# A change to a kernel

A Trainium2 kernel in raw Bass. Each change is traced through the code before it is run; then its result is given, and at the end why.

## The inputs

From the reference program:

~~~python
D_MODEL = 1024
BATCH = 1
SEQ = 1024
DEPTH = 1
HG_HEADS = 4
HG_DK = 128
HG_DV = 128
HG_WIDTH = HG_HEADS * HG_DK
HG_CHUNK = 64
DA_HEADS = 4
DA_HEAD = 64
DA_VDIM = 2 * DA_HEAD
DA_QK_WIDTH = DA_HEADS * 2 * DA_HEAD
DA_WIDTH = DA_HEADS * DA_VDIM
Q_BLOCK = 128
ROPE_THETA = 10000.0
N_GROUPS = 4
EXPERTS_PER_GROUP = 8
N_EXPERTS = N_GROUPS * EXPERTS_PER_GROUP
TOP_K = 2
D_FF_EXPERT = 512
MOE_BLOCK = 128
EPS = 1e-6
IN_COLS = 4 * HG_WIDTH + 2 * DA_QK_WIDTH + DA_WIDTH + 2 * D_MODEL
HEAD_DIM = 64
MIX_WIDTH = D_MODEL
A_HEADS = (MIX_WIDTH // 2) // HEAD_DIM
A_KV_HEADS = 2
A_GROUP = A_HEADS // A_KV_HEADS
B_HEADS = (MIX_WIDTH // 2) // HEAD_DIM
WINDOW = 128
BLOCK = 128
D_FF = 4 * D_MODEL
A_Q_W = A_HEADS * HEAD_DIM
A_KV_W = A_KV_HEADS * HEAD_DIM
B_W = B_HEADS * HEAD_DIM
IN_SPLITS = tuple(np.cumsum([A_Q_W, A_KV_W, A_KV_W, B_W, B_W, B_W]).tolist())
IN_WIDTH = A_Q_W + 2 * A_KV_W + 3 * B_W + B_HEADS
_drawn_inputs = setup_inputs
def setup_inputs(seed=0):
    out = dict(first_inputs(seed))
    for name, value in second_inputs(seed + 1).items():
        if name != "x":
            out[name + "_2"] = value
    return out
def setup_inputs(seed=0):
    import zlib
    import numpy as np
    out = dict(_drawn_inputs(seed))
    spreads = {}
    factors = {'hg_out_norm': 3.116,
     'b_router_group': 3.491,
     'attn_norm_g_2': 5.658,
     'q_norm_a_2': 8.0,
     'k_norm_a_2': 8.0,
     'sink_logits_2': 193.978,
     'q_norm_b_2': 8.0,
     'k_norm_b_2': 8.0,
     'mlp_norm_g_2': 3.506}
    for name, (base, spread) in spreads.items():
        noise = np.random.default_rng([zlib.crc32(name.encode()), seed]).standard_normal(out[name].shape)
        drawn = base * np.exp(spread * noise) if base else spread * noise
        out[name] = __import__('jax').numpy.asarray(drawn.astype(out[name].dtype))
    for name, factor in factors.items():
        out[name] = (out[name] * factor).astype(out[name].dtype)
    return out
~~~

## The kernel

This version passes the check below. Parts that the changes do not touch are left out, as marked.

~~~python
from contextlib import ExitStack
import math
import numpy as np
import concourse.bass as bass
import concourse.mybir as mybir
from concourse.alu_op_type import AluOpType as ALU
ACT = mybir.ActivationFunctionType
AX = mybir.AxisListType
F32, F32R, BF16, I32 = mybir.dt.float32, mybir.dt.float32r, mybir.dt.bfloat16, mybir.dt.int32
P = 128
S, D = 1024, 1024
NT, ND = S // P, D // P
N = 512
# ... lines 14 to 26 left out
HD, AH, AKV, BH = 64, 8, 2, 8
# ... lines 28 to 30 left out
RING = 4
def chain(eng, sem):
    n = [0]
    def done(ins):
        n[0] += 1
        ins.then_inc(sem, 1)
        return n[0]
    def then(ins):
        eng.wait_ge(sem, done(ins))
# ... lines 40 to 53 left out
class Env:
    def __init__(self, nc, ctx, dram):
        self.nc, self.ctx, self.d, self.nsem = nc, ctx, dram, 0
        base = (nc.sbuf_base + 31) // 32 * 32
        ctx.enter_context(nc.sbuf_tensor("arena", [P, 207 * KB // 4], F32))
        self.mem = Mem(nc, base)
        self.pair = [ctx.enter_context(nc.psum_tensor(f"banks{i}", [P, 2 * N], F32)) for i in range(4)]
        self.bank = [self.pair[i // 2][:, i % 2 * N:i % 2 * N + N] for i in range(8)]
# ... lines 62 to 73 left out
    def sem(self, name):
        self.nsem += 1
        self.sems.append(self.nc.alloc_semaphore(name=f"{name}_{self.nsem}"))
        return self.sems[-1]
# ... lines 78 to 86 left out
        self.sync, self.scalar, self.vector, self.tensor, self.ready = sync, scalar, vector, tensor, ready
class FirstColumns:
    BETWEEN = 3
    def __init__(self, v, w, cols, gain, raw_kb, hi_kb, lo_kb, gain_kb, small_kb, ready, free, link_name):
        at, sem = v.mem.at, v.sem
        self.v, self.w, self.gain, self.cols, self.ready, self.free = v, w, gain, cols, ready, free
# ... lines 93 to 101 left out
        self.link = sem(link_name)
# ... lines 103 to 159 left out
    def multiply(self, pe, t):
        rows_ = slice(t * P, (t + 1) * P)
        hi, lo, out = self.v.act_hi, self.v.act_lo, self.v.bank[t % 2][:, :]
        pe.wait_ge(self.act_lo_done, 2 * t + 2)
        if t >= 2:
            pe.wait_ge(self.free, t - 1)
        for k in range(ND):
            if t == 0:
                pe.wait_ge(self.lo_done, k + 1)
            pe.matmul(out, hi[:, k, rows_], self.hi[:, k, :], start=(k == 0), stop=False)
            pe.matmul(out, hi[:, k, rows_], self.lo[:, k, :], start=False, stop=False)
            mm = pe.matmul(out, lo[:, k, rows_], self.hi[:, k, :], start=False, stop=(k == ND - 1))
            if k == (self.BETWEEN if t else self.BETWEEN_FIRST) and t + 1 < NT:
                self.turn(pe, t + 1)
        mm.then_inc(self.ready, 1)
# ... lines 175 to 233 left out
class FirstOfBlock2(FirstColumns):
    SPARE = (38, 10)
    XS, SLOTS, BETWEEN_FIRST = 3, 3, FirstColumns.BETWEEN
    def __init__(self, v):
# ... lines 238 to 242 left out
        self.added, self.second_in = v.sem("added"), v.sem("second_row_in")
# ... lines 244 to 247 left out
    def sync(self, sp):
# ... lines 249 to 251 left out
        for t in range(1, NT):
            if t >= self.SLOTS:
                sp.wait_ge(self.added, t - self.SLOTS + 1)
            sp.dma_start(self.y[t % self.SLOTS][:, :, :], rows_of[t, :, 0:TOPK, :]).then_inc(self.rows_in[t], 16)
    def square(self, act, t):
        act.wait_ge(self.added, t + 1)
# ... lines 258 to 276 left out
    def vector(self, dve):
        _, then = chain(dve, self.link)
        def add(t):
            x = self.v.xres[:, t, :]
            for k in range(TOPK):
                dve.wait_ge(self.second_in if t == 0 and k else self.rows_in[t], 16)
                ins = dve.scalar_tensor_tensor(out=x, in0=self.y_row(t, k), scalar=self.v.e_w[:, k, t:t + 1], in1=x, op0=ALU.mult, op1=ALU.add)
                if k == 0:
                    then(ins)
            ins.then_inc(self.added, 1)
# ... lines 287 to 296 left out
    def __init__(self, kind, parts, cols, act, k, first, last, b0=0):
        self.kind, self.parts, self.cols, self.act, self.k = kind, parts, cols, act, k
        self.first, self.last, self.b0 = first, last, b0
        self.after = None
        self.units = NT if kind == "nat" else 2 * (cols // P)
class Ring:
    def __init__(self, v):
        self.v = v
        self.landed = [v.sem(f"w_landed{i}") for i in range(RING)]
# ... lines 306 to 321 left out
class LastColumns:
    XS = 4
    def __init__(self, v, w, gain, act, raw_kb, hi_kb, lo_kb, gain_kb, junk_kb, xs_kb, start, free, freed):
        at, sem = v.mem.at, v.sem
# ... lines 326 to 334 left out
        self.out_done, self.added, self.squared = sem("last_out"), sem("last_added"), sem("last_squared")
# ... lines 336 to 351 left out
    def multiply(self, pe, t):
        hi, lo = self.act
        rows_ = slice(t * P, (t + 1) * P)
        out = self.v.bank[t % 2][:, :]
        if t < 2:
            pe.wait_ge(self.free, self.freed + t + 1)
        else:
            pe.wait_ge(self.added, t - 1)
        for k in range(ND):
            if t == 0:
                pe.wait_ge(self.lo_done, k + 1)
            pe.matmul(out, hi[:, k, rows_], self.hi[:, k, :], start=(k == 0), stop=False)
            pe.matmul(out, hi[:, k, rows_], self.lo[:, k, :], start=False, stop=False)
            mm = pe.matmul(out, lo[:, k, rows_], self.hi[:, k, :], start=False, stop=(k == ND - 1))
        mm.then_inc(self.out_done, 1)
    def add(self, dve, t):
        dve.wait_ge(self.out_done, t + 1)
        x = self.v.xres[:, t, N:]
        dve.tensor_tensor(x, self.v.bank[t % 2], x, ALU.add).then_inc(self.added, 1)
    def square(self, act, t):
        act.wait_ge(self.added, t + 1)
# ... lines 373 to 403 left out
def dense_stage(v, tiles, dve_program, act_steps=None, act_after=None, sp_before=None, sp_steps=None, sems=None, prelude=None, tail=None, ring=None, head=None):
    nc, sem = v.nc, v.sem
    started = RING if ring else 0
    ring = ring or Ring(v)
    landed, hi_done, lo_done, used = ring.landed, ring.hi_done, ring.lo_done, sem("w_used")
    ready, free = sems
    act_steps, sp_steps = act_steps or {}, sp_steps or {}
    turns = [(tile, range(tile.units), n) for n, tile in enumerate(tiles)]
    with nc.Block() as block:
        @block.sync
        def _(sp):
            def load(sp, i):
                if i >= RING:
                    sp.wait_ge(lo_done, i - RING + 1)
                for ap, c0, c1 in turns[i][0].parts:
                    sp.dma_start(v.w_raw[:, i % RING, c0:c1], ap).then_inc(landed[i % RING], 16)
# ... lines 420 to 442 left out
        def _(act):
            def high(act, i):
                cols = turns[i][0].cols
                act.wait_ge(landed[i % RING], arrived[i])
                if i >= RING:
                    act.wait_ge(*spent[i - RING])
                act.activation(v.w_hi[:, i % RING, :cols], v.w_raw[:, i % RING, :cols], ACT.Copy).then_inc(hi_done, 1)
# ... lines 450 to 463 left out
        def _(pool):
            def low(pool, i):
                cols = turns[i][0].cols
                pool.wait_ge(hi_done, i + 1)
                pool.tensor_tensor(v.w_lo[:, i % RING, :cols], v.w_raw[:, i % RING, :cols],
                                   v.w_hi[:, i % RING, :cols].bitcast(F32), ALU.subtract).then_inc(lo_done, 1)
# ... lines 470 to 485 left out
        def _(pe):
            freed = [0] * 8
            banks = 0
# ... lines 489 to 496 left out
            for i, (tile, units, n) in enumerate(turns):
                pe.wait_ge(lo_done, i + 1)
                if tile.after:
                    pe.wait_ge(*tile.after)
                hi, lo = tile.act
                w_hi, w_lo = v.w_hi[:, i % RING, :tile.cols], v.w_lo[:, i % RING, :tile.cols]
                for u in units:
# ... lines 504 to 506 left out
                    if tile.kind == "nat":
                        t = slice(u * P, (u + 1) * P)
                        out = v.bank[b][:, :tile.cols]
                        prods = [(hi[:, tile.k, t], w_hi), (hi[:, tile.k, t], w_lo), (lo[:, tile.k, t], w_hi)]
                    else:
# ... lines 512 to 514 left out
                        prods = [(w_hi[:, c], hi[:, tile.k, t]), (w_hi[:, c], lo[:, tile.k, t]), (w_lo[:, c], hi[:, tile.k, t])]
# ... lines 516 to 521 left out
                    elif u == units[-1]:
                        mm.then_inc(used, 1)
            if tail:
                tail.tensor(pe)
def rows(w, k, c0, c1):
    return w[k * P:(k + 1) * P, c0:c1]
# ... lines 528 to 532 left out
        at, sem = v.mem.at, v.sem
# ... lines 534 to 591 left out
        at, sem = v.mem.at, v.sem
# ... lines 593 to 600 left out
        self.ready, self.read = sem("gate_ready"), sem("gate_read")
# ... lines 602 to 653 left out
def project1_stage(v):
    nc, at, sem, d = v.nc, v.mem.at, v.sem, v.d
# ... lines 656 to 670 left out
    ready, free = sem("bank_ready"), sem("bank_free")
    tables, link = sem("tables"), sem("dve_link")
# ... lines 673 to 707 left out
    def after(g, offset, f):
# ... lines 709 to 721 left out
        done, then = chain(dve, link)
# ... lines 723 to 728 left out
        def norm(name, heads, gain, before, meanwhile=None):
# ... lines 730 to 754 left out
def hgrn_stage(v):
    nc, at, sem, d = v.nc, v.mem.at, v.sem, v.d
# ... lines 757 to 772 left out
    consts, link, lb_exp, sig = sem("consts"), sem("dve_link"), sem("lb_exp"), sem("sig")
# ... lines 774 to 789 left out
    with nc.Block() as block:
# ... lines 791 to 805 left out
        def _(act):
# ... lines 807 to 817 left out
            def rows(h):
                for half in range(2):
                    n = 2 * h + half
                    act.wait_ge(tr_done, n + 1)
                    if h:
                        act.wait_ge(u_done, 2 * h)
                    act.activation(k_rows[:, 4 * half:4 * half + 4, :],
                                   v.bank[0][:, :].rearrange("p (t c) -> p t c", t=4), ACT.Copy).then_inc(rows_done, 1)
# ... lines 826 to 894 left out
        def _(dve):
# ... lines 896 to 935 left out
            def states(h, half):
                dve.wait_ge(u_done, 2 * h + half + 1)
                for c in range(8 * half, 8 * half + 8):
                    u = own_sum(c)
                    if c == 0:
                        if h:
                            dve.wait_ge(o_done, 2 * h)
                        ins = dve.tensor_copy(st[:, 0, :], u)
                    else:
                        dve.wait_ge(state_done, NCH * h + c)
                        ins = dve.scalar_tensor_tensor(out=st[:, c, :], in0=st[:, c - 1, :], scalar=dec[:, h % 2, c:c + 1], in1=u,
                                                       op0=ALU.mult, op1=ALU.add)
                    ins.then_inc(state_done, 1)
# ... lines 949 to 1001 left out
        def _(pe):
# ... lines 1003 to 1012 left out
            for h in range(HG_H):
# ... lines 1014 to 1042 left out
                for half in range(2):
# ... lines 1044 to 1047 left out
                    for tt in range(4 * half, 4 * half + 4):
                        pair = (2 * tt, 2 * tt + 1)
# ... lines 1050 to 1062 left out
        mm = pe.matmul(pair[:, c], q_both, k_both[:, c], start=False, stop=(c.stop < nk))
    return pe.matmul(pair[:, nk - P:nk], v.ident_bf[:, :], v.mask_bf[:, :], start=False, stop=True)
def diff_attention_stage(v):
    nc, at, sem, d = v.nc, v.mem.at, v.sem, v.d
# ... lines 1067 to 1085 left out
    link, lam_loaded, lam_dot, lam_exp = sem("dve_link"), sem("lam_loaded"), sem("lam_dot"), sem("lam_exp")
# ... lines 1087 to 1098 left out
    FIRST_FILL, FILL = 16, (20, 20, 18, 14, 9, 6, 4, 1)
    fills = [(FILL[i] // 2, FILL[i] - FILL[i] // 2) for i, _ in units]
    FIRST = 2 * HG_BLOCKS
    total = np.cumsum([FIRST_FILL] + [x for pair in fills for x in pair]).tolist()
# ... lines 1103 to 1110 left out
    with nc.Block() as block:
# ... lines 1112 to 1212 left out
        def _(dve):
# ... lines 1214 to 1248 left out
            for p, (i, h) in enumerate(units):
                nk = (i + 1) * P
                for j, a in enumerate(SIDES):
                    dve.wait_ge(scored, 2 * p + j + 1)
                    dve.tensor_reduce(nmax[:, p % 4, a:a + 1], v.pair[a][:, :nk], AX.X, ALU.max, negate=True).then_inc(maxed, 1)
# ... lines 1254 to 1340 left out
def turn_rows(v, chunk, order=None, load=None, gains=None, scale=None):
    nc, sem = v.nc, v.sem
# ... lines 1343 to 1345 left out
    scaled, link = sem("turn_scaled"), sem("turn_link")
# ... lines 1347 to 1388 left out
def branch_stage(v):
    nc, at, sem, d = v.nc, v.mem.at, v.sem, v.d
# ... lines 1391 to 1404 left out
    ready, free, link = sem("bank_ready"), sem("bank_free"), sem("dve_link")
# ... lines 1406 to 1409 left out
    used = []
# ... lines 1411 to 1437 left out
        done, then = chain(dve, link)
# ... lines 1439 to 1485 left out
def router_rows(v, last):
    at, sem, d = v.mem.at, v.sem, v.d
# ... lines 1488 to 1497 left out
    xT_done, logit, logit_read, link = sem("xT_done"), sem("logit"), sem("logit_read"), sem("dve_link")
# ... lines 1499 to 1574 left out
    at, sem = v.mem.at, v.sem
# ... lines 1576 to 1588 left out
def router_stage(v):
    nc, at, sem, d = v.nc, v.mem.at, v.sem, v.d
# ... lines 1591 to 1601 left out
    A = [at(f"route{i}", f + 31 + i, [P, NT * NE]) for i in range(12)]
    B = [at(f"small{i}", f + 43 + 0.25 * i, [P, NT * NE8]) for i in range(12)]
    cmp_ = at("cmp", f + 48, [P, NSLOT_BLK * NE])
    before = at("before", f + 57, [P, NT + 1, NE])
# ... lines 1606 to 1609 left out
    link = sem("dve_link")
# ... lines 1611 to 1617 left out
    with nc.Block() as block:
# ... lines 1619 to 1635 left out
        def _(dve):
# ... lines 1637 to 1664 left out
            dve.wait_ge(link, done(dve.memset(tmp[:, :], 0.0)))
# ... lines 1666 to 1681 left out
            dve.wait_ge(link, done(dve.memset(tmp[:, :], 0.0)))
            dve.tensor_tensor(A[3][:, :], A[1][:, :], A[2][:, :], ALU.add).then_inc(chosen, 1)
            dve.wait_ge(chosen, 1)
            for t in range(NT):
                ins = dve.tensor_tensor(before[:, t + 1, :], before[:, t, :], A[3][:, t * NE:(t + 1) * NE], ALU.add)
                if t < NT - 1:
                    then(ins)
                else:
                    ins.then_inc(chosen, 1)
# ... lines 1691 to 1752 left out
def experts_stage(v):
    nc, at, sem, d = v.nc, v.mem.at, v.sem, v.d
# ... lines 1755 to 1782 left out
    with nc.Block(no_gpsimd_drain=True) as block:
# ... lines 1784 to 1818 left out
        def _(pool):
            n_loops = loops(pool)
            def index(j, slots, count):
                pool.tensor_copy(idx[j][:, :], slots).then_inc(idx_set, 1)
                pool.wait_ge(idx_set, count)
                pool.sem_inc(idx_seen, 1)
# ... lines 1825 to 1832 left out
            def block_rows(i, p, more, count):
# ... lines 1834 to 1841 left out
                pool.sem_inc(y_seen, 1)
                index(2 + p, v.slots[:, bass.ds(b, 1), :].rearrange("p o c -> p (o c)"), count)
                pool.wait_ge(y_read, 2 * b + 4)
                pool.sem_inc(y_seen, 1)
# ... lines 1846 to 1913 left out
        def _(dve):
# ... lines 1915 to 1943 left out
            dve.sem_inc(hid_done, 1)
            dve.sem_inc(y_read, 2)
# ... lines 1946 to 1963 left out
        def _(pe):
# ... lines 1965 to 1975 left out
            def up(i, c, p, bank):
                half = c % 2
                pe.wait_ge(lo_done, PAIR * i + c + 1)
                for k in range(KD // 2):
                    cols, kk = slice(k * N, (k + 1) * N), half * KD // 2 + k
                    mm = three(bank[:, :], [x[:, kk, :] for x in xT[p]], [w[c % SLOTS][:, cols] for w in (hi, lo)], kk == 0, kk == KD - 1)
                mm.then_inc(w_used, 1)
# ... lines 1983 to 2055 left out
def project2_stage(v):
    nc, at, sem, d = v.nc, v.mem.at, v.sem, v.d
# ... lines 2058 to 2076 left out
    ready, free, link, tables = head.ready, head.free, sem("dve_link"), sem("tables")
# ... lines 2078 to 2083 left out
    def save_xres(sp):
        sp.wait_ge(head.added, NT)
# ... lines 2086 to 2105 left out
        done, then = chain(dve, link)
# ... lines 2107 to 2161 left out
    dense_stage(v, tiles, dve_program, steps, sp_before=load_tables, sp_steps={RING: [save_xres], 20: [load_attention]}, sems=(ready, free), head=head)
# ... lines 2163 to 2177 left out
def attention2_stage(v):
    nc, at, sem, d = v.nc, v.mem.at, v.sem, v.d
# ... lines 2180 to 2206 left out
    halves = [-(-u.width // N) for u in units]
# ... lines 2208 to 2212 left out
        before = min(7, starts[t] - starts[t - 1])
# ... lines 2214 to 2216 left out
    link, cum_ready, columns = sem("dve_link"), sem("cum_ready"), sem("columns")
# ... lines 2218 to 2232 left out
    with nc.Block() as block:
# ... lines 2234 to 2237 left out
        def _(act):
            def prepare(t, step):
                for b, bank in enumerate(staged(t, step)):
                    act.wait_ge(tr_ready, 2 * STEPS * t + 2 * step + b + 1)
                    heads = slice(4 * b, 4 * b + 4)
                    if step == 0:
                        moves = ((q_hi[t % 2][0:BAUG, heads, :], bank, slice(0, BAUG)), (q_both[t % 2][TOP, heads, :], bank, TOP))
                    elif step == 1:
                        moves = ((k_hi[0:BAUG, heads, tile(t)], bank, slice(0, BAUG)), (k_both[BOTTOM, heads, tile(t)], bank, TOP))
                    elif b == 0:
                        moves = tuple((qaT[g][r, :, :], bank, r) for g, r in enumerate((TOP, BOTTOM)))
                    else:
                        moves = ((kaT[:, tile(t)].rearrange("p (a t) -> p a t", t=P), bank[:, 0:P], slice(0, P)),)
# ... lines 2251 to 2260 left out
            for p, u in enumerate(units):
# ... lines 2262 to 2265 left out
                if u.window:
                    for a in range(HALF):
                        c = slice(a * u.keys, (a + 1) * u.keys)
                        act.activation(q[:, c], q[:, c], ACT.Exp, bias=nmax[:, s, a:a + 1], accum_out=sums[:, s, a:a + 1]).then_inc(exped, 1)
                    act.activation(snk[:, s, :], snk[:, s, :], ACT.Exp).then_inc(exped, 1)
                else:
# ... lines 2272 to 2275 left out
                    for a in range(u.n):
                        act.activation(q[:, a * u.keys:(a + 1) * u.keys], v.pair[p % 2][:, u.in_pair(a)], ACT.Exp, bias=nmax[:, s, a:a + 1],
# ... lines 2278 to 2283 left out
        def _(dve):
            done, then = chain(dve, link)
            def prepare(t, step):
                for b, bank in enumerate(staged(t, step)):
                    heads = slice(4 * b, 4 * b + 4)
# ... lines 2289 to 2292 left out
                    elif step == 1:
# ... lines 2294 to 2296 left out
            def turn_out(p):
                if halves[p] < 2:
# ... lines 2299 to 2304 left out
            def out(p):
# ... lines 2306 to 2314 left out
                else:
                    then(dve.reciprocal(inv[:, s, 0:u.n], sums[:, s, 0:u.n]))
                    made = v.out_b[:, u.i, u.h * HD:(u.h + u.n) * HD]
                    if u.n == 1:
                        dve.tensor_scalar(made, v.bank[6 + p % 2][:, 0:HD], inv[:, s, 0:1], None, ALU.mult).then_inc(weigh_read, 1)
                    else:
                        dve.tensor_tensor(made.rearrange("p (a d) -> p a d", d=HD), v.bank[6 + p % 2][:, 0:u.n * HD].rearrange("p (a d) -> p a d", d=HD),
# ... lines 2322 to 2324 left out
            total = v.bank[7][:, NT * BH:2 * NT * BH].rearrange("p (t h) -> p t h", h=BH)
# ... lines 2326 to 2332 left out
            for i in range(1, NT):
                then(dve.tensor_tensor(R[:, i, :, 0:i], R[:, i - 1, :, 0:i], total[:, i - 1, :].unsqueeze(2).broadcast_to([P, BH, i]), ALU.add))
# ... lines 2335 to 2341 left out
            for p, u in enumerate(units):
                dve.wait_ge(scored, p + 1)
                s, q = p % 4, probs[:, p % 3, :]
                if u.window:
# ... lines 2346 to 2350 left out
                    for a in range(HALF):
                        c = slice(a * u.keys, (a + 1) * u.keys)
                        ins = dve.tensor_tensor_reduce(q[:, c], v.pair[p % 2][:, c], alibi[u.g][:, a, 2 * P - u.keys:], 1.0, -3.0e38,
                                                       ALU.add, ALU.max, mraw[:, s, a:a + 1])
                        (done if a < HALF - 1 else then)(ins)
# ... lines 2356 to 2358 left out
                else:
                    kept = v.pair[p % 2][:, 0:u.n * u.apart].rearrange("p (a c) -> p a c", a=u.n)[:, :, 0:u.keys]
# ... lines 2361 to 2373 left out
        def _(pe):
# ... lines 2375 to 2377 left out
            def prepare(t, step):
                for b, bank in enumerate(staged(t, step)):
# ... lines 2380 to 2382 left out
                    elif b == 0:
# ... lines 2384 to 2386 left out
                    for a, x in enumerate(parts):
# ... lines 2388 to 2393 left out
            def scores(p):
# ... lines 2395 to 2401 left out
                elif p >= 2:
                    pe.wait_ge(exped, exped_upto[p - 1])
                pair, s = v.pair[p % 2], u.i % 2
                if u.window:
                    for a in range(HALF):
                        mm = pe.matmul(pair[:, a * u.keys:(a + 1) * u.keys], qaT[u.g][:, a, :], kaT[:, (u.i + 1) * P - u.keys:(u.i + 1) * P],
                                       start=True, stop=True)
                else:
                    for a in range(u.n):
                        h, own = u.h + a, pair[:, a * u.apart:a * u.apart + u.keys]
# ... lines 2412 to 2418 left out
            def turn(p):
# ... lines 2420 to 2427 left out
                if halves[p] > 1:
# ... lines 2429 to 2461 left out
def output2_stage(v):
    sem, d = v.sem, v.d
# ... lines 2464 to 2467 left out
    ready, free, x_in = sem("bank_ready"), sem("bank_free"), sem("x_in")
# ... lines 2469 to 2473 left out
        for t in range(NT):
            dve.wait_ge(ready, t + 1)
            x = v.xres[:, t, 0:N]
            dve.tensor_tensor(x, v.bank[t], x, ALU.add).then_inc(free, 1)
    last = LastColumns(v, d["w_out_2"], d["mlp_norm_g_2"], act, FREE, FREE + 16, FREE + 32, FREE + 48, FREE + 52, FREE + 56,
                       prelude.ready, free, 0)
    dense_stage(v, tiles, dve_program, sp_steps={RING: [load_x]}, sems=(ready, free), prelude=prelude, tail=mlp_rows(v, last, ready))
class Rounds:
# ... lines 2482 to 2487 stand in the diff
        at, sem, d = v.mem.at, v.sem, v.d
        self.v = v
        self.x = at("xT", ACTS, [P, ND, S])
        self.slot = [at(f"w_quarter{i}", kb, [P, 4, N]) for i, kb in enumerate((RINGS, RINGS + 8, RINGS + 16, FREE + 56))]
        self.a = [at(f"a_parts{i}", kb, [P, 2, 2, N], F32R) for i, kb in enumerate((FREE, ACTS + 32, ACTS + 40))]
        self.b = [at(f"b_parts{i}", kb, [P, 2, 2, N], F32R) for i, kb in enumerate((FREE + 8, ACTS + 48, ACTS + 56))]
        self.totals = at("totals", ACTS, [P, 4, 4, N])
        self.hid, self.sums = at("hid", FREE + 16, [P, ND, S]), at("sums", FREE + 48, [P, 4, N])
        self.landed = [sem(f"quarter_landed{i}") for i in range(4)]
        self.a_landed, self.stored = [sem(f"a_landed{i}") for i in range(self.RING)], [sem(f"a_stored{i}") for i in range(self.RING)]
        self.a_added, self.b_added = sem("a_added"), sem("b_added")
        self.a_hi, self.b_hi, self.a_lo, self.b_lo = sem("a_hi"), sem("b_hi"), sem("a_lo"), sem("b_lo")
        self.used, self.ready = sem("parts_used"), sem("bank_ready")
        self.copied, self.summed, self.joined = sem("copied"), sem("summed"), sem("joined")
        self.rectified, self.squared = sem("rectified"), sem("squared")
        self.slots = [{"11": 0, "12": 1, "22": 2, "21": 3}]
        for r in range(1, self.COUNT):
            p = self.slots[-1]
            self.slots.append({"11": p["22"], "12": p["12"], "22": p["21"], "21": p["11"]})
        self.loads = [[sum(1 for q in self.slots[:r + 1] for x in q.values() if x == n) for n in range(4)] for r in range(self.COUNT)]
        self.n_a_added, self.n_b_added, self.n_a_made = [0], [0], [0]
        for q in range(self.COUNT * self.PARTS):
            r, p, _ = self.of(q)
            made = self.makes_a(r)
            self.n_a_added.append(self.n_a_added[-1] + (made and self.A[p][0] == "S"))
            self.n_b_added.append(self.n_b_added[-1] + (self.B[p][0] == "T"))
            self.n_a_made.append(self.n_a_made[-1] + made)
        self.n_copied, self.n_summed = [0], [0]
        for g in range(self.COUNT * self.PRODUCTS):
            by_act = self.copies(g)
            self.n_copied.append(self.n_copied[-1] + 2 * by_act)
            self.n_summed.append(self.n_summed[-1] + 2 * (not by_act))
    def of(self, q):
        return q // self.PARTS, q % self.PARTS // 2, q % 2
    def up(self, r):
        return r % 2 == 0
    def makes_a(self, r):
# ... lines 2525 to 2537 stand in the diff
    def total(self, p, h):
        return self.totals[:, self.SUMMED_APART.index(p), 2 * h:2 * h + 2, :]
    def rows(self, name, h):
        t, n = int(name[0]) - 1, int(name[1]) - 1
        return self.v.xres[:, 4 * t + 2 * h:4 * t + 2 * h + 2, n * N:(n + 1) * N]
    def weights(self, r, name, h):
        return self.slot[self.slots[r][name]][:, 2 * h:2 * h + 2, :]
    def a_source(self, q):
        r, p, h = self.of(q)
        return self.sums[:, 2 * h:2 * h + 2, :] if self.A[p][0] == "S" else self.quarter(self.x if r == 0 else self.hid, self.A[p], h)
    def b_source(self, q):
        r, p, h = self.of(q)
# ... lines 2550 to 2554 left out
        if r:
            eng.wait_ge(self.squared, 8 * (r // 2) + 2 * self.DONE_ORDER.index(name) + h + 1)
    def load(self, sp, r, name):
        d, (k, n) = self.v.d, (int(name[0]) - 1, int(name[1]) - 1)
        c = r // 2 * D
        if self.up(r):
            w = d["w_up_2"][k * N:(k + 1) * N, c + n * N:c + (n + 1) * N]
        else:
# ... lines 2563 to 2568 stand in the diff
            act.wait_ge(*self.spent(q - self.RING))
        if self.B[p][0] == "T":
            act.wait_ge(self.b_added, self.n_b_added[q + 1])
        else:
            self.wait_weights(act, r, self.B[p])
        act.activation(self.b[q % self.RING][:, :, 0, :], self.b_source(q), ACT.Copy).then_inc(self.b_hi, 1)
    def a_high(self, act, q):
        r, p, h = self.of(q)
        if not self.makes_a(r):
            return
        if q >= self.RING:
            act.wait_ge(*self.spent(q - self.RING))
        if self.RING <= q < self.RING + self.PARTS:
            act.wait_ge(self.stored[q % self.RING], 16 * (q // self.RING))
# ... lines 2583 to 2586 left out
        act.activation(self.a[q % self.RING][:, :, 0, :], self.a_source(q), ACT.Copy).then_inc(self.a_hi, 1)
    def b_low(self, dve, q):
        x = self.b[q % self.RING]
        dve.wait_ge(self.b_hi, q + 1)
        dve.tensor_tensor(x[:, :, 1, :], self.b_source(q), x[:, :, 0, :].bitcast(F32), ALU.subtract).then_inc(self.b_lo, 1)
    def a_low(self, dve, q):
        if self.makes_a(self.of(q)[0]):
            x = self.a[q % self.RING]
            dve.wait_ge(self.a_hi, self.n_a_made[q + 1])
            dve.tensor_tensor(x[:, :, 1, :], self.a_source(q), x[:, :, 0, :].bitcast(F32), ALU.subtract).then_inc(self.a_lo, 1)
    def b_add(self, dve, q):
        r, p, h = self.of(q)
# ... lines 2599 to 2601 left out
        left, right = {"T1": ("12", "11"), "T2": ("22", "11"), "T3": ("22", "12"), "T4": ("21", "11")}[name]
        self.wait_weights(dve, r, left)
        self.wait_weights(dve, r, right)
        dve.wait_ge(self.b_lo, q - 1)
        out = self.b_source(q)
        dve.tensor_tensor(out, self.weights(r, left, h), out, ALU.subtract).then_inc(self.b_added, 1)
    def a_add(self, dve, q):
        r, p, h = self.of(q)
        name = self.A[p]
        if name[0] != "S" or not self.makes_a(r):
# ... lines 2612 to 2614 left out
        dve.wait_ge(self.a_lo, self.n_a_made[q - 1])
        if name == "S1":
            for part in ("21", "22"):
                self.wait_squared(dve, r, part, h)
            ins = dve.tensor_tensor(out, self.quarter(x, "21", h), self.quarter(x, "22", h), ALU.add)
        elif name == "S2":
            self.wait_squared(dve, r, "11", h)
            ins = dve.tensor_tensor(out, out, self.quarter(x, "11", h), ALU.subtract)
        elif name == "S4":
            self.wait_squared(dve, r, "12", h)
            ins = dve.tensor_tensor(out, self.quarter(x, "12", h), out, ALU.subtract)
        else:
            ins = dve.tensor_tensor(out, self.quarter(x, "11", h), self.quarter(x, "21", h), ALU.subtract)
        ins.then_inc(self.a_added, 1)
def mlp_rows(v, last, ready):
    sem = v.sem
    made = sem("xT_made")
# ... lines 2632 to 2641 left out
    def scalar(act):
        def copy(t):
            for h in range(2):
                act.wait_ge(last.turned, 2 * t + h + 1)
                act.activation(part(w.x, t, h), bank(t, h), ACT.Copy).then_inc(made, 1)
        last.high(act)
        for t in range(NT):
# ... lines 2649 to 2651 left out
            if t == 4:
                act.wait_ge(last.lo_done, ND)
                w.b_high(act, 0)
                act.wait_ge(made, 2 * 4)
# ... lines 2656 to 2659 left out
    def vector(dve):
        _, then = chain(dve, sem("dve_link"))
        for t in range(NT):
            last.add(dve, t)
            last.norm(dve, then, t)
            if t == 5:
                dve.wait_ge(last.lo_done, ND)
                w.b_low(dve, 0)
                w.a_low(dve, 0)
    def tensor(pe):
        for t in range(NT):
# ... lines 2671 to 2682 stand in the diff
        at = 2 * p + 4 - (w.up(r) and p >= 5)
        (copies_at if w.copies(g) else sums_at).setdefault(r * PARTS + at, []).append(g)
        if w.up(r) and p >= 3:
            rectified_at.setdefault(r * PARTS + (11, 12, 13, 15)[p - 3], []).append(g)
    def hidden(name, h):
        return w.quarter(w.hid, name, h)
    def squares(g):
        return 8 * (g // PRODUCTS // 2) + 2 * w.DONE_ORDER.index(w.C[g % PRODUCTS])
    with nc.Block() as block:
        @block.sync
        def _(sp):
            w.load(sp, 0, "21")
            for r in range(w.COUNT):
                for i in range(PARTS):
                    q = r * PARTS + i
                    kept = d["x_parts"][i]
                    if r == 0:
                        sp.wait_ge(w.a_lo, q + 1)
                        sp.dma_start(kept, w.a[q % RING_][:, :, :, :].bitcast(F32)).then_inc(w.stored[q % RING_], 16)
                    elif w.up(r):
                        if r == 2 and i == 0:
                            for n in range(RING_):
                                sp.wait_ge(w.stored[n], 16 * len(range(n, PARTS, RING_)))
                        sp.wait_ge(*w.spent(q - RING_))
                        sp.dma_start(w.a[q % RING_][:, :, :, :].bitcast(F32), kept).then_inc(w.a_landed[q % RING_], 16)
                    if r + 1 < w.COUNT and i in (10, 13):
                        sp.wait_ge(w.b_lo, r * PARTS + (10 if i == 10 else 14))
                        for name in (("11", "12") if i == 10 else ("22", "21")):
                            w.load(sp, r + 1, name)
        @block.scalar
        def _(act):
# ... lines 2714 to 2719 stand in the diff
                    act.activation(dst, w.banks(g, h), ACT.Copy).then_inc(w.copied, 1)
            def rectify(g):
                p = g % PRODUCTS
                for h in range(2):
                    if p < 5:
                        act.wait_ge(w.joined, 4 * (g // PRODUCTS // 2) + 2 * (p - 3) + h + 1)
                    else:
                        act.wait_ge(w.summed, w.n_summed[g] + h + 1)
# ... lines 2728 to 2741 left out
            for i, name in enumerate(w.DONE_ORDER):
                t, n = int(name[0]) - 1, int(name[1]) - 1
                for h in range(2):
                    act.wait_ge(finished, 2 * i + h + 1)
                    t0 = 4 * t + 2 * h
                    act.dma_start(d["out"][t0 * P:(t0 + 2) * P, n * N:(n + 1) * N].rearrange("(t p) c -> p t c", p=P),
                                  w.rows(name, h)).then_inc(out_stored, 16)
            act.wait_ge(out_stored, 16 * 8)
        @block.vector
        def _(dve):
            done, then = chain(dve, link)
            def add_up(g, sem=None):
                r, p = divmod(g, PRODUCTS)
                for h in range(2):
                    dve.wait_ge(w.ready, 4 * g + 2 * h + 2)
                    if w.up(r):
                        out = hidden(w.C[p] if p != 2 and p != 4 else "21", h)
                        x = hidden({2: "11", 3: "22", 4: "21", 5: "11", 6: "21"}[p], h)
                        if p in (2, 3):
                            dve.wait_ge(w.copied, w.n_copied[r * PRODUCTS + p - 2] + h + 1)
                    else:
# ... lines 2763 to 2768 stand in the diff
                        dve.wait_ge(w.joined, 4 * (r // 2) + (2 if p == 4 else 4))
                    dve.tensor_tensor(out, w.banks(g, h), x, ALU.add).then_inc(w.summed, 1)
                if w.up(r) and p in (3, 4):
                    for h in range(2):
# ... lines 2773 to 2805 stand in the diff
            def late(q):
                r, p, h = w.of(q)
                return not w.up(r) and p == 1 and h == 0
            for q in range(LAST):
                if late(q):
                    adds(q)
                if q + 1 < LAST and not late(q + 1):
                    adds(q + 1)
                if q:
                    w.b_low(dve, q)
# ... lines 2816 to 2863 stand in the diff
    loaded, made = v.sem("constants"), v.sem("constants_bf")
    with nc.Block() as block:
        @block.sync
        def _(sp):
            sp.dma_start(v.ident[:, :], d["ident"]).then_inc(loaded, 16)
            sp.dma_start(v.mask_f[:, :], d["mask"]).then_inc(loaded, 16)
        @block.vector
        def _(dve):
            dve.wait_ge(loaded, 32)
            dve.tensor_copy(v.ident_bf[:, :], v.ident[:, :]).then_inc(made, 1)
            dve.tensor_copy(v.mask_bf[:, :], v.mask_f[:, :]).then_inc(made, 1)
def program(nc, dram, out, until=99, dump=None):
    with ExitStack() as ctx:
        d = dict(dram)
        for name, shape, dt in (("gateT", (2, ND, P, S), F32), ("hog", (S, HG_W), F32), ("o_hg", (S, HG_W), F32),
                                ("dq", (S, DA_W), F32), ("dk", (S, DA_W), F32), ("dv", (S, DA_W), F32), ("xn", (S, D), F32),
                                ("y", (TOPK * S, D), F32), ("xres", (S, D), F32), ("x_parts", (Rounds.PARTS, P, 2, 2, N), F32)):
# ... lines 2881 to 2886 left out
        for n, stage in enumerate(stages):
# ... lines 2888 to 2923 left out
def layout(inputs):
    out = {}
    for name, a in inputs.items():
# ... lines 2927 to 2929 left out
        elif name not in ("hg_lb",) and a.shape[0] == 1:
# ... lines 2931 to 2945 left out
~~~

## The check

Each version is built for the chip and then run in the instruction-level simulator with its race detector on. The run must end, and the outputs must be finite and agree with the reference within bounds. A version can fail by a data race, a semaphore race, a deadlock, NaN or inf, wrong values, a read of memory that it has not written, or a refusal by the build. The simulator fills memory that was never written with NaN and refuses most reads of bytes that still belong to an earlier tile. The race detector takes semaphore waits and drains, with what follows from them, as order. Queue order serves between TensorE's matmuls and transposes, except in the row-tile case below; on another engine it does not order a compute instruction's write after an earlier compute instruction's read, whatever the distance. It also counts as data races, when nothing orders them, two engines on one PSUM bank and 32-partition quadrant, reads included; two matmuls from different row tiles of one tiling mode into one bank and quadrant; and two Pool instructions in which different Q7 cores both read or both write the same 16 partitions, the cores being counted from each operand's start partition. A wait on an engine's compute instruction covers its earlier compute instructions. Most reads of SBUF or PSUM bytes last written under another tensor's name are refused, padding included.

## Change 1, to the kernel above

~~~diff
--- before.py
+++ after.py
@@ -2482,6 +2482,7 @@
     A, B, C = ("11", "S1", "S2", "S4", "S3", "12", "22"), ("11", "T1", "T2", "22", "T3", "21", "T4"), ("11", "22", "12", "12", "22", "11", "21")
     SUMMED_APART = (0, 1, 2, 4)
     PARTS, RING, PRODUCTS = 14, 3, 7
+    PAIRS = ((3, 0), (1, 2))
     COUNT = 2 * DFF // D
     DONE_ORDER = ("12", "22", "11", "21")
     def __init__(self, v):
@@ -2525,13 +2526,13 @@
         return r == 0 or not self.up(r)
     def copies(self, g):
         r, p = divmod(g, self.PRODUCTS)
-        return p in ((0, 1) if self.up(r) else self.SUMMED_APART if r == 1 else ())
+        return p in ((0, 1) if self.up(r) else self.SUMMED_APART if r == 1 else (0, 1) if r == self.COUNT - 1 else ())
     def spent(self, q):
         return (self.ready, 4 * (q // 2 + 1)) if q % 2 else (self.used, q // 2 + 1)
     def read(self, g, h):
         return (self.copied, self.n_copied[g] + h + 1) if self.copies(g) else (self.summed, self.n_summed[g] + h + 1)
     def banks(self, g, h):
-        return self.v.pair[2 * (g % 2) + h].rearrange("p (u c) -> p u c", c=N)
+        return self.v.pair[self.PAIRS[g % 2][h]].rearrange("p (u c) -> p u c", c=N)
     def quarter(self, x, name, h):
         t, k = int(name[0]) - 1, int(name[1]) - 1
         return x[:, 4 * k + 2 * h:4 * k + 2 * h + 2, t * N:(t + 1) * N]
@@ -2563,6 +2564,31 @@
             w = d["w_down_2"][c + k * N:c + (k + 1) * N, n * N:(n + 1) * N]
         i = self.slots[r][name]
         sp.dma_start(self.slot[i][:, :, :], w.rearrange("(k p) c -> p k c", p=P)).then_inc(self.landed[i], 16)
+    def multiply(self, pe, g, u, q, j, start, stop):
+        a, b, s = self.a[q % self.RING], self.b[q % self.RING], slice(u * P, (u + 1) * P)
+        out = self.v.bank[2 * self.PAIRS[g % 2][u // 2] + u % 2][:, :]
+        if self.up(g // self.PRODUCTS):
+            prods = [(b[:, j, 0, s], a[:, j, 0, :]), (b[:, j, 0, s], a[:, j, 1, :]), (b[:, j, 1, s], a[:, j, 0, :])]
+        else:
+            prods = [(a[:, j, 0, s], b[:, j, 0, :]), (a[:, j, 0, s], b[:, j, 1, :]), (a[:, j, 1, s], b[:, j, 0, :])]
+        for n, (left, right) in enumerate(prods):
+            mm = pe.matmul(out, left, right, start=(start and n == 0), stop=(stop and n == 2))
+        return mm
+    def wait_parts(self, pe, q):
+        r = self.of(q)[0]
+        if self.makes_a(r):
+            pe.wait_ge(self.a_lo, self.n_a_made[q + 1])
+        else:
+            pe.wait_ge(self.a_landed[q % self.RING], 16 * sum(1 for x in range(q + 1) if not self.makes_a(self.of(x)[0]) and x % self.RING == q % self.RING))
+        pe.wait_ge(self.b_lo, q + 1)
+    def first_part(self, pe, added):
+        self.wait_parts(pe, 0)
+        for u in range(4):
+            if u >= 2:
+                pe.wait_ge(added, NT - 3 + u)
+            for j in range(2):
+                mm = self.multiply(pe, 0, u, 0, j, j == 0, False)
+        mm.then_inc(self.used, 1)
     def b_high(self, act, q):
         r, p, _ = self.of(q)
         if q >= self.RING:
@@ -2671,12 +2697,13 @@
             last.multiply(pe, t)
             if t:
                 last.turn(pe, t - 1, made)
+        w.first_part(pe, last.added)
         last.turn(pe, NT - 1, made)
     return Tail(sync, scalar, gpsimd, vector, tensor)
 def mlp_stage(v):
     nc, d, w = v.nc, v.d, v.mlp
     PARTS, RING_, PRODUCTS, LAST = w.PARTS, w.RING, w.PRODUCTS, w.COUNT * w.PARTS
-    out_stored, finished, link = v.sem("out_stored"), v.sem("finished"), v.sem("dve_link")
+    out_stored, finished, folded, link = v.sem("out_stored"), v.sem("finished"), v.sem("folded"), v.sem("dve_link")
     copies_at, rectified_at, sums_at = {}, {}, {}
     for g in range(w.COUNT * PRODUCTS):
         r, p = divmod(g, PRODUCTS)
@@ -2714,6 +2741,8 @@
             def copy(g):
                 r, p = divmod(g, PRODUCTS)
                 act.wait_ge(w.a_lo, w.n_a_made[r * PARTS])
+                if r == w.COUNT - 1:
+                    act.wait_ge(folded, 1)
                 for h in range(2):
                     act.wait_ge(w.ready, 4 * g + 2 * h + 2)
                     dst = hidden(w.C[p], h) if w.up(r) else w.total(p, h)
@@ -2763,6 +2792,12 @@
                         out = x = w.total(p, h) if p in w.SUMMED_APART else w.rows(w.C[p], h)
                         if p in w.SUMMED_APART:
                             dve.wait_ge(w.copied, w.n_copied[2 * PRODUCTS])
+                        if r == w.COUNT - 1:
+                            dve.wait_ge(link, made["folded"])
+                            if p in (2, 4):
+                                x = w.total(p - 2, h)
+                            if p == 2:
+                                dve.wait_ge(w.copied, w.n_copied[g])
                     if w.n_summed[g]:
                         dve.wait_ge(w.summed, w.n_summed[g])
                     if w.up(r) and p >= 4:
@@ -2773,33 +2808,56 @@
                         dve.wait_ge(w.summed, w.n_summed[g] + h + 1)
                         x = hidden(w.C[p], h)
                         dve.tensor_tensor(x, hidden("21", h), x, ALU.add).then_inc(w.joined, 1)
-            def finish():
+            def halves(name):
+                return [w.rows(name, h) for h in range(2)]
+            def join(x, y, after=(), into=None):
+                for n in after:
+                    dve.wait_ge(link, n)
+                for h in range(2):
+                    ins = dve.tensor_tensor(x[h], x[h], y[h], ALU.add)
+                    if into:
+                        ins.then_inc(into, 1)
+                    else:
+                        n = done(ins)
+                return n
+            p1, p5, p6, p7 = ([w.total(p, h) for h in range(2)] for p in w.SUMMED_APART)
+            x11, x12, x21, x22 = (halves(name) for name in ("11", "12", "21", "22"))
+            made = {}
+            def fold(i):
+                dve.wait_ge(w.summed, w.n_summed[(w.COUNT - 2) * PRODUCTS - (2 if i < 2 else 0)])
+                if i == 1:
+                    made["u2"] = join(p6, p1)
+                    join(x11, p1)
+                elif i == 3:
+                    made["u3"] = join(p7, p6, [made["u2"]])
+                    made["x12"] = join(x12, p6)
+                elif i == 4:
+                    made["x12"] = join(x12, p5, [made["x12"]])
+                    made["x22"] = join(x22, p5)
+                elif i == 6:
+                    made["x22"] = join(x22, p7, [made["x22"], made["u3"]])
+                    made["folded"] = join(x21, p7)
+                    dve.wait_ge(link, made["folded"])
+                    dve.sem_inc(folded, 1)
+            def last_joins(i):
                 final = (w.COUNT - 1) * PRODUCTS
-                p1, p5, p6, p7 = ([w.total(p, h) for h in range(2)] for p in w.SUMMED_APART)
-                x11, x12, x21, x22 = ([w.rows(name, h) for h in range(2)] for name in ("11", "12", "21", "22"))
-                def join(x, y):
-                    for h in range(2):
-                        n = done(dve.tensor_tensor(x[h], x[h], y[h], ALU.add))
-                    return n
-                def finished_by(x, y):
-                    for h in range(2):
-                        dve.tensor_tensor(x[h], x[h], y[h], ALU.add).then_inc(finished, 1)
-                dve.wait_ge(w.summed, w.n_summed[final + 5])
-                join(p6, p1)
-                n = join(x12, p5)
-                dve.wait_ge(link, n)
-                finished_by(x12, p6)
-                join(p7, p6)
-                n = join(x22, p5)
-                dve.wait_ge(link, n)
-                finished_by(x22, p7)
-                join(x21, p7)
-                n = join(x11, p1)
-                dve.wait_ge(link, n)
-                for p, x in ((5, x11), (6, x21)):
-                    for h in range(2):
-                        dve.wait_ge(w.ready, 4 * (final + p) + 2 * h + 2)
-                        dve.tensor_tensor(x[h], w.banks(final + p, h), x[h], ALU.add).then_inc(finished, 1)
+                if i == 9:
+                    dve.wait_ge(w.summed, w.n_summed[final + 3])
+                    join(x11, p1)
+                    made["x22"] = join(x22, p5)
+                elif i == 11:
+                    dve.wait_ge(w.summed, w.n_summed[final + 4])
+                    n = join(x12, p5)
+                    join(x12, p6, [n], finished)
+                elif i == 13:
+                    dve.wait_ge(w.summed, w.n_summed[final + 5])
+                    join(x22, p7, [made["x22"]], finished)
+                    n = join(x21, p7)
+                    dve.wait_ge(link, n)
+                    for p, x in ((5, x11), (6, x21)):
+                        for h in range(2):
+                            dve.wait_ge(w.ready, 4 * (final + p) + 2 * h + 2)
+                            dve.tensor_tensor(x[h], w.banks(final + p, h), x[h], ALU.add).then_inc(finished, 1)
             def adds(q):
                 w.b_add(dve, q)
                 w.a_add(dve, q)
@@ -2816,48 +2874,36 @@
                     w.a_low(dve, q)
                 for g in sums_at.get(q, ()):
                     add_up(g)
-            finish()
+                if q // PARTS == w.COUNT - 2:
+                    fold(q % PARTS)
+                elif q // PARTS == w.COUNT - 1:
+                    last_joins(q % PARTS)
         @block.tensor
         def _(pe):
-            def multiply(g, u, q, j, start, stop):
-                a, b, s = w.a[q % RING_], w.b[q % RING_], slice(u * P, (u + 1) * P)
-                out = v.bank[4 * (g % 2) + u][:, :]
-                if w.up(g // PRODUCTS):
-                    prods = [(b[:, j, 0, s], a[:, j, 0, :]), (b[:, j, 0, s], a[:, j, 1, :]), (b[:, j, 1, s], a[:, j, 0, :])]
-                else:
-                    prods = [(a[:, j, 0, s], b[:, j, 0, :]), (a[:, j, 0, s], b[:, j, 1, :]), (a[:, j, 1, s], b[:, j, 0, :])]
-                for n, (left, right) in enumerate(prods):
-                    mm = pe.matmul(out, left, right, start=(start and n == 0), stop=(stop and n == 2))
-                return mm
-            def wait_parts(q):
-                r = w.of(q)[0]
-                if w.makes_a(r):
-                    pe.wait_ge(w.a_lo, w.n_a_made[q + 1])
-                else:
-                    pe.wait_ge(w.a_landed[q % RING_], 16 * sum(1 for x in range(q + 1) if not w.makes_a(w.of(x)[0]) and x % RING_ == q % RING_))
-                pe.wait_ge(w.b_lo, q + 1)
             final = w.COUNT * PRODUCTS - 1
             for g in range(final):
                 for h in range(2):
                     q = 2 * g + h
-                    wait_parts(q)
+                    if q == 0:
+                        continue
+                    w.wait_parts(pe, q)
                     for j in range(2):
                         for u in range(4):
                             if h == 0 and j == 0 and u % 2 == 0 and g >= 2:
                                 pe.wait_ge(*w.read(g - 2, u // 2))
-                            mm = multiply(g, u, q, j, h == 0 and j == 0, h == 1 and j == 1)
+                            mm = w.multiply(pe, g, u, q, j, h == 0 and j == 0, h == 1 and j == 1)
                             if h == 1 and j == 1:
                                 mm.then_inc(w.ready, 1)
                     if h == 0:
                         mm.then_inc(w.used, 1)
             for h in range(2):
-                wait_parts(2 * final + h)
+                w.wait_parts(pe, 2 * final + h)
             for u in range(4):
                 if u % 2 == 0:
                     pe.wait_ge(*w.read(final - 2, u // 2))
                 for h in range(2):
                     for j in range(2):
-                        mm = multiply(final, u, 2 * final + h, j, h == 0 and j == 0, h == 1 and j == 1)
+                        mm = w.multiply(pe, final, u, 2 * final + h, j, h == 0 and j == 0, h == 1 and j == 1)
                 mm.then_inc(w.ready, 1)
 def constants_stage(v):
     nc, d = v.nc, v.d
~~~

### Trace

1. Hunks in order.
- `PAIRS = ((3, 0), (1, 2))` is added. Even products now use banks 6,7,0,1 and odd ones 2 to 5.
- `copies` adds products 0 and 1 of round 7 (COUNT = 8). `banks` goes through PAIRS.
- `multiply` and `wait_parts` move into `Rounds`, and `first_part` is added there. `first_part` runs part q = 0 and increments `used`.
- The tail calls `w.first_part(pe, last.added)` before the last turn.
- `mlp_stage` gains the semaphore `folded`. `copy` waits on it in round 7.
- `add_up` in round 7 waits on `link`, reads `total(p - 2)` for p = 2 and 4, and waits `copied` for p = 2.
- `finish` is replaced by `fold(i)` in round 6 and `last_joins(i)` in round 7, over xres and totals, with semaphores `link`, `summed`, `finished` and `folded`.
- The PE loop skips q = 0.

2. Bank map. `multiply` uses `bank[2 * PAIRS[g % 2][u // 2] + u % 2]`. For g = 0 that gives 6,7,0,1, and for g = 1 it gives 2,3,4,5. `banks(g,h)` reads pairs 3 and 0, or 1 and 2, the same banks. `read(g - 2, u // 2)` names the half that holds them. The two mappings agree.

3. Does `first_part` overwrite a bank still being read? `last.multiply` uses `bank[t % 2]`. Bank 0 is last read by `last.add` for t = 6, and u = 2 waits `added >= 7`. Bank 1 is read for t = 7, and u = 3 waits 8. Banks 6 and 7 were read by the DVE in the output sums. `wait_parts(pe, 0)` waits `b_lo >= 1`, issued by the DVE at t = 5 after those sums, so that wait covers them. Which banks the turns use is in left-out lines, so nothing is concluded about them.

4. Can `first_part` hang? `a_lo` and `b_lo` need the DVE at t = 5. `added >= 8` needs `out_done` 8, whose matmuls were issued before `first_part`. Turn 6 is also already issued. None of the printed waits needs turn 7.

5. Accumulation. Part 0 has start only at j = 0, n = 0 in each of four banks, and stop False. Part q = 1 continues with start False. `used` reaches 1 once, because q = 0 is skipped later, so `spent(0) = (used, 1)` keeps its count. The `a` and `b` slots are not reused before `spent`.

6. Arithmetic of the regrouping. The old end gave x12 + p5 + p6 + p1, x22 + p5 + p7 + p6 + p1, x21 + p7 + p6 + p1 and x11 + p1.
The folds of rounds 1, 3 and 5 make p6 += p1, x11 += p1, p7 += p6, x12 += p6 then p5, x22 += p5 then p7, and x21 += p7.
Round 7 overwrites p1 and p5, makes p6 = bank + p1 and p7 = bank + p6, and joins likewise. The sums match.
In `join` with `into`, `return n` has n bound by `for n in after`, since both such calls pass a non-empty list.

7. Round 7 order. `copy(49)` comes at key 98 + 4 = 102. `folded` is raised at q = 90 after `dve.wait_ge(link, made["folded"])`, so overwriting p1 and p5 follows their last reads. `add_up(51)` waits `n_copied[51]`, which covers both copies. `add_up(53)` waits `n_summed[53]`, which covers total(2). `last_joins(9)` reads x11 and x22 after the `link` wait. `last_joins(13)` waits for `made["x22"]`. These close.

8. Now `fold` itself, round 6, q from 84. When is round 5 complete? For a down round `at = 2 * p + 4`. g = 40 (p = 5, C "11") has key 70 + 14 = 84, so i = 0. g = 41 (p = 6, "21") has key 86, so i = 2. g = 39 has key 82.
At q = 84 `add_up(40)` executes `dve.tensor_tensor(out, w.banks(g, h), x, ALU.add).then_inc(w.summed, 1)` with `out = x = w.rows("11", h)`, writing xres rows x11.
At q = 85 `fold(1)` waits `w.n_summed[(w.COUNT - 2) * PRODUCTS - 2]`, which is `n_summed[40]`. That list counts g < 40, so the two increments of g = 40 are not in it. Then `join(p6, p1)` runs, and `join(x11, p1)` reads and rewrites x11.

9. Question: does some other wait between the two cover `add_up(40)`?
- `adds(86)`: B[1] is "T1", which waits on weights and `b_lo >= 85`. That count comes from `b_low(84)`, issued before `add_up(40)`. `a_add` does nothing, because round 6 is up and makes no a part.
- `b_low(85)` waits `b_hi >= 86`, from ACT's `b_high(85)`. That needs `spent(82) = (used, 42)`, reached by the PE at g = 41, whose banks waited on `read(39)`. Only g = 42's matmuls wait for `read(40)`, and they give used = 43, needed first by `b_high(87)`.
- ACT copies of round 6 start at key 88, and its rectify keys begin at 84 + 11. Neither brings a wait on summed of g = 40 before `b_high(85)`.
- Round 6's weights were loaded after `b_lo >= 80` and 84, also earlier than `add_up(40)`.
- `sums_at[85]` is empty, and `join(p6, p1)` passes no `after`.
No printed wait covers it.

10. Does the DVE queue supply the order? The Trainium skill's Vector engine page states that the DRAIN does not make a same-engine read after write safe without a semaphore, though it also says one intervening DVE op removed the staleness on silicon. Several ops lie between here, so the chip might well give right values. The check, however, counts waits and drains, and among compute instructions grants queue order only between TensorE's matmuls and transposes, except in the row-tile case. The other dependences in the change, such as `made["u2"]` from i = 1 to i = 3, carry a wait across similar distance. The old `finish` joined x11 after a wait on `n_summed[54]`, which covered g = 40, and that cover went with the removed block.

11. The other folds. `fold(3)` and later wait `n_summed[42]`, covering g = 41 on x21. x12 and x22 were written by g = 38 or not at all within the uncovered range, and p6 and p1 are within g < 40. Only x11 at `fold(1)` is exposed.

12. Weighing. Banks, counts, values and the handover of part 0 hold on the printed lines. The one fault is the unordered write by `add_up(40)` against the read and write by `join(x11, p1)`. It stands on every schedule, since no wait names it. The forecast is a data race in xres. What could overturn it is the detector accepting same-engine distance for a read after a write.

Verdict before the run: it fails with a data race (chance of passing: 22 in 100).

### Result

The version failed with a data race.

~~~text
RaceCondition: Single-core race (core 0)
READ(xres_6_54) without proper synchronization with prior op WRITE(xres_6_54) which is DVE instruction #2418, but this READ is only synchronized with DVE instructions through #2417.
Prior Instruction I-19014 : DVE TensorTensor wait:S[summed_307]>=60 out=[dt.float32@xres_6_54_set:[[8192, 128], [1024, 2], [1, 512]]] in=[dt.float32@banks3_set:[[1024, 128], [1, 1024]], dt.float32@xres_6_54_set:[[8192, 128], [1024, 2], [1, 512]]] op=AluOpType.add  update:S[summed_307]++1
Current Instruction I-19028 : DVE TensorTensor out=[dt.float32@xres_6_54_set:[[8192, 128], [1024, 2], [1, 512]]] in=[dt.float32@xres_6_54_set:[[8192, 128], [1024, 2], [1, 512]], dt.float32@totals_285_16266_set:[[8192, 128], [1, 1024]]] op=AluOpType.add  update:S[dve_link_322]++1
~~~

## Trying a fix

Steps 8 and 9 found this: #2418 is `add_up(40)` for h = 0, waiting `summed` >= 60, and I-19028 is `join(x11, p1)`. `fold(1)` waits only `n_summed[40]` = 60, and needs `n_summed[41]` = 62. Moving the wait's index keeps the early fold.

~~~diff
--- before.py
+++ after.py
@@ -2825,5 +2825,5 @@
             made = {}
             def fold(i):
-                dve.wait_ge(w.summed, w.n_summed[(w.COUNT - 2) * PRODUCTS - (2 if i < 2 else 0)])
+                dve.wait_ge(w.summed, w.n_summed[(w.COUNT - 2) * PRODUCTS - (1 if i < 2 else 0)])
                 if i == 1:
                     made["u2"] = join(p6, p1)
~~~

At q = 84 both increments of `add_up(40)` are issued before `fold(0)` runs, so a wait for 62 cannot hang and orders both halves before `join(x11, p1)`. Product 41 comes at q = 86, before `fold(2)` waits 64. The later joins name their producers through `link`, `summed` or `copied` on the printed lines. The remaining risk is a second race that this one hid in round 7 or in left-out lines. Chance of passing: 89 in 100.

The patched version passed the check.

The pass confirms that waiting for product 40's two sums ends the reported race, and names no second one; the patched version was not run on a chip. The patch cures the fault and leaves the rest of the change whole. `join(p6, p1)`, which does not need product 40, now waits for it as well. A separate wait for 62 just before `join(x11, p1)` would leave that join free.

## Why change 1 failed

The rule is the check's: on the Vector engine only a wait or drain, with what follows from it, orders a read after a write. The kernel before the change was protected by `dve.wait_ge(w.summed, w.n_summed[final + 5])` in `finish`, a count that includes round 5's sums.

On a chip harm is unlikely (not run): the Trainium skill's Vector engine page says one intervening DVE op removed the stale read on trn2, and five stand between: the h = 1 sum, `b_add(86)`, `b_low(85)` and two of `join(p6, p1)`.

The trace in hindsight. Steps 8 and 9 decided it and hold. The message's "only synchronized with DVE instructions through #2417" closes step 12's doubt whether distance on one engine would serve. Step 3 left the banks of the turns open, their lines being left out; the patched version keeps that placement and passed, so the check accepts it.

To carry over. When joins at the end of a kernel are spread into a running loop, recount for each moved read what the new wait's prefix count includes: a list entry `n[g]` that counts products below g does not cover product g, even if its write was issued one trip earlier on the same engine.
